# A change to a kernel

A Trainium2 kernel in raw Bass. Each change is traced through the code before it is run; then its result is given, and at the end why.

## The inputs

From the reference program:

~~~python
D_MODEL = 1024
BATCH = 1
SEQ = 2048
DEPTH = 2
HEAD_DIM = 64
SB_HEADS = 6
RET_HEADS = 6
MEM_HEADS = 4
MEM_TOKENS = 256
SB_WIDTH = SB_HEADS * HEAD_DIM
RET_WIDTH = RET_HEADS * HEAD_DIM
MEM_WIDTH = MEM_HEADS * HEAD_DIM
MIX_WIDTH = SB_WIDTH + RET_WIDTH + MEM_WIDTH
IN_WIDTH = 4 * SB_WIDTH + 4 * RET_WIDTH + 2 * MEM_WIDTH
Q_BLOCK = 128
RET_CHUNK = 128
ROPE_BASE = 10000.0
EPS = 1e-6
kernel_name = "hybrid_stickbreaking_retention_memory"
_drawn_inputs = setup_inputs
def setup_inputs(seed: int = 0) -> dict:
    key = jax.random.key(seed)
    ks = jax.random.split(key, 12)
    f32 = jnp.float32
    x = jax.random.normal(ks[0], (BATCH, SEQ, D_MODEL), f32)
    mem = jax.random.normal(ks[1], (BATCH, MEM_TOKENS, D_MODEL), f32)
    offsets = jax.random.randint(ks[2], (BATCH, 1), 0, 1024, dtype=jnp.int32)
    positions = (jnp.arange(SEQ, dtype=jnp.int32)[None, :] + offsets).astype(jnp.int32)
    norm_g = 1.0 + 0.02 * jax.random.normal(ks[3], (DEPTH, D_MODEL), f32)
    w_in = jax.random.normal(ks[4], (DEPTH, D_MODEL, IN_WIDTH), f32) * D_MODEL ** -0.5
    w_out = jax.random.normal(ks[5], (DEPTH, MIX_WIDTH, D_MODEL), f32) * MIX_WIDTH ** -0.5
    mem_norm_g = 1.0 + 0.02 * jax.random.normal(ks[6], (DEPTH, D_MODEL), f32)
    w_mem_kv = jax.random.normal(ks[7], (DEPTH, D_MODEL, 2 * MEM_WIDTH), f32) * D_MODEL ** -0.5
    mem_q_norm_g = 1.0 + 0.02 * jax.random.normal(ks[8], (DEPTH, HEAD_DIM), f32)
    mem_k_norm_g = 1.0 + 0.02 * jax.random.normal(ks[9], (DEPTH, HEAD_DIM), f32)
    ret_norm_g = 1.0 + 0.02 * jax.random.normal(ks[10], (DEPTH, RET_WIDTH), f32)
    return {"x": x, "mem": mem, "positions": positions, "norm_g": norm_g, "w_in": w_in,
            "w_out": w_out, "mem_norm_g": mem_norm_g, "w_mem_kv": w_mem_kv,
            "mem_q_norm_g": mem_q_norm_g, "mem_k_norm_g": mem_k_norm_g, "ret_norm_g": ret_norm_g}
def setup_inputs(seed=0):
    import zlib
    import numpy as np
    out = dict(_drawn_inputs(seed))
    spreads = {}
    factors = {'mem_norm_g': 8.0, 'mem_q_norm_g': 8.0, 'mem_k_norm_g': 8.0, 'ret_norm_g': 5.699}
    for name, (base, spread) in spreads.items():
        noise = np.random.default_rng([zlib.crc32(name.encode()), seed]).standard_normal(out[name].shape)
        drawn = base * np.exp(spread * noise) if base else spread * noise
        out[name] = __import__('jax').numpy.asarray(drawn.astype(out[name].dtype))
    for name, factor in factors.items():
        out[name] = (out[name] * factor).astype(out[name].dtype)
    return out
~~~

## The kernel

This version passes the check below. Parts that the changes do not touch are left out, as marked.

~~~python
from contextlib import ExitStack
import numpy as np
import concourse.bass as bass
from concourse import mybir
F32 = mybir.dt.float32
F32R = mybir.dt.float32r
I32 = mybir.dt.int32
ALU = mybir.AluOpType
ACT = mybir.ActivationFunctionType
AX = mybir.AxisListType
P = 128
D_MODEL = 1024
SEQ = 2048
DEPTH = 2
HD = 64
SB_HEADS, RET_HEADS, MEM_HEADS = 6, 6, 4
MEM_TOKENS = 256
IN_WIDTH = (4 * SB_HEADS + 4 * RET_HEADS + 2 * MEM_HEADS) * HD
EPS = 1e-6
ROPE_BASE = 10000.0
KC = D_MODEL // P
TILES = SEQ // P
SPAN = 512
SPANS = SEQ // SPAN
NBLK = IN_WIDTH // P
SBP, RETP, MEMP = SB_HEADS // 2, RET_HEADS // 2, MEM_HEADS // 2
_SB, _RET, _MEM = 0, 4 * SBP, 4 * SBP + 4 * RETP
ORDER = list(range(_SB, _SB + 2 * SBP))
RETQ = len(ORDER)
# ... lines 30 to 36 left out
GATE0 = len(ORDER)
# ... lines 38 to 41 left out
ALLP = MIXP + MEMP
C_ID, C_MASK, C_AVG = 0, P, 2 * P
# ... lines 44 to 67 left out
def wide(ap, n):
    return ap.unsqueeze(2).broadcast_to([ap.shape[0], ap.shape[1], n])
def build(nc, x, mem, positions, norm_g, w_in, w_out, mem_norm_g, w_mem_kv, mem_q_norm_g, mem_k_norm_g,
          ret_norm_g, consts, out):
    proj = nc.dram_tensor("proj", (NBLK * P, SEQ), F32, kind="Internal").ap()
    proj_lo = nc.dram_tensor("proj_lo", (RETQ * P, SEQ), F32, kind="Internal").ap()
    mixed = nc.dram_tensor("mixed", (MIXP * P, SEQ), F32, kind="Internal").ap()
    rotary = nc.dram_tensor("rotary", (2 * P, SEQ), F32, kind="Internal").ap()
    mem_k = nc.dram_tensor("mem_k", (DEPTH, P, MEMP * MEM_TOKENS), F32, kind="Internal").ap()
    mem_v = nc.dram_tensor("mem_v", (DEPTH, P, 2 * MEM_HEADS * HD), F32, kind="Internal").ap()
    x_in = x.rearrange("b s d -> (b s) d")
    x_run = out.rearrange("b s d -> (b s) d")
    with ExitStack() as ctx:
        cst = ctx.enter_context(nc.sbuf_tensor("cst", [P, C_ALL], F32))
# ... lines 82 to 87 left out
class Phase:
# ... lines 89 to 94 left out
    def sb(self, name, shape, dt=F32):
        return self.stack.enter_context(self.nc.sbuf_tensor(f"{self.name}_{name}", shape, dt))
    def ps(self, name, shape):
        return self.stack.enter_context(self.nc.psum_tensor(f"{self.name}_{name}", shape, F32))
    def sem(self, name):
        s = self.stack.enter_context(self.nc.semaphore(f"{self.name}_{name}"))
        self.sems.append(s)
        return s
    def block(self):
        return self.inner.enter_context(self.nc.Block())
    def __exit__(self, *e):
        self.inner.__exit__(*e)
        if e[0] is None:
            for s in self.sems:
                self.nc.sync.sem_clear(s)
            self.nc.all_engine_barrier()
        self.stack.__exit__(*e)
def prologue(nc, cst, x_in, x_run, mem, positions, mem_norm_g, w_mem_kv, gq, gk, consts, rotary, mem_k, mem_v):
# ... lines 113 to 118 stand in the diff
        turns = ph.sb("turns", [P, SEQ])
        rest = ph.sb("rest", [P, SEQ])
# ... lines 121 to 144 stand in the diff
            ph.sem(n) for n in ("sq_ready", "root_ready", "turned", "kv_ready", "k_turned"))
        dve, act = ph.sem("dve"), ph.sem("act")
        var_ready, rows_ready, cols_ready, kn_ready, out_ready, ang_ready = (
            ph.sem(n) for n in ("var_ready", "rows_ready", "cols_ready", "kn_ready", "out_ready", "ang_ready"))
# ... lines 149 to 183 stand in the diff
                    act_e.wait_ge(sq_ready, m)
                nc.scalar.activation(junk[:, :], m_rows[:, m, :], ACT.Square, accum_out=var[:, m:m + 1]).then_inc(sq_ready, 1)
            act_e.wait_ge(var_ready, 1)
            nc.scalar.activation(t[:, 0:MT], var[:, 0:MT], ACT.Ln).then_inc(act, 1)
            act_e.wait_ge(act, 1)
            nc.scalar.activation(y[:, 0:MT], t[:, 0:MT], ACT.Exp, scale=-0.5).then_inc(root_ready, 1)
            act_e.wait_ge(ang_ready, 1)
# ... lines 191 to 204 stand in the diff
            pe.wait_ge(rows_ready, MT)
            for c in range(KC):
                for m in range(MT):
                    k = c * MT + m
                    mm = nc.tensor.transpose(ps_t[:, k // 4, (k % 4) * P:(k % 4 + 1) * P], m_rows[:, m, c * P:(c + 1) * P],
                                             cst[:, C_ID:C_ID + P])
            mm.then_inc(turned, 1)
# ... lines 212 to 228 stand in the diff
        def _(v):
            n = [0]
            def step(ins):
                n[0] += 1
                ins.then_inc(dve, 1)
                v.wait_ge(dve, n[0])
            def newton(a, b):
                step(nc.vector.tensor_tensor(t[:, a:b], y[:, a:b], y[:, a:b], ALU.mult))
                step(nc.vector.scalar_tensor_tensor(t[:, a:b], t[:, a:b], -0.5, var[:, a:b], ALU.mult, ALU.mult))
                step(nc.vector.scalar_tensor_tensor(y[:, a:b], t[:, a:b], 1.5, y[:, a:b], ALU.add, ALU.mult))
            v.wait_ge(sq_ready, MT)
            nc.vector.tensor_scalar(var[:, 0:MT], var[:, 0:MT], 1.0 / D_MODEL, EPS, ALU.mult, ALU.add).then_inc(var_ready, 1)
            v.wait_ge(var_ready, 1)
            v.wait_ge(root_ready, 1)
# ... lines 243 to 248 stand in the diff
            step(nc.vector.tensor_scalar(ang[:, :], ang[:, :], cst[:, C_FREQ:C_FREQ + 1], None, ALU.mult))
            big = 1.5 * 2.0 ** 23
            c1, c2 = 6.28125, 0.0019340515136718750
            c3 = 2 * np.pi - c1 - c2
            for i, dst in ((0, rest), (1, turns)):
                step(nc.vector.tensor_scalar(turns[:, :], ang[:, :], float(1 / (2 * np.pi)), 0.25 if i == 0 else 0.0, ALU.mult, ALU.add))
                step(nc.vector.tensor_scalar(turns[:, :], turns[:, :], big, None, ALU.add))
                step(nc.vector.tensor_scalar(turns[:, :], turns[:, :], big, None, ALU.subtract))
                if i == 0:
                    step(nc.vector.scalar_tensor_tensor(rest[:, :], turns[:, :], -c1, ang[:, :], ALU.mult, ALU.add))
                    step(nc.vector.scalar_tensor_tensor(rest[:, :], turns[:, :], -c2, rest[:, :], ALU.mult, ALU.add))
                    step(nc.vector.scalar_tensor_tensor(rest[:, :], turns[:, :], -float(c3), rest[:, :], ALU.mult, ALU.add))
                    step(nc.vector.tensor_scalar(rest[:, :], rest[:, :], float(np.pi / 2), 3.1415925, ALU.add, ALU.min))
                    nc.vector.tensor_scalar(rest[:, :], rest[:, :], -3.1415925, None, ALU.max).then_inc(ang_ready, 1)
                else:
                    step(nc.vector.scalar_tensor_tensor(ang[:, :], turns[:, :], -c1, ang[:, :], ALU.mult, ALU.add))
# ... lines 265 to 300 stand in the diff
        h_lo = ph.sb("h_lo", [P, KC, SEQ], F32R)
        x_t = ph.sb("x_t", [P, XR, D_MODEL])
        table = x_t[:, :, :].rearrange("p (a b) n -> p a (b n)", a=2)
        junk = ph.sb("junk", [P, D_MODEL])
        hg = ph.sb("hg", [P, 2, KC, P])
        g_c = ph.sb("g_c", [P, KC])
        var, y, t, lv = (ph.sb(n, [P, TILES]) for n in ("var", "y", "t", "lv"))
        w_raw = ph.sb("w_raw", [P, 2, KC, P])
        w_hi = ph.sb("w_hi", [P, 2, KC, P], F32R)
        w_lo = ph.sb("w_lo", [P, 2, KC, P], F32R)
        stage = ph.sb("stage", [P, SPANS, SPAN])
        extra = ph.sb("extra", [P, SPANS, SPAN])
        ps_t = [ph.ps(f"ps_t{i}", [P, KC, P]) for i in range(2)]
        ps_a = [ph.ps(f"ps_a{i}", [P, SPAN]) for i in range(SPANS)]
        x_loaded = [ph.sem(f"x_loaded{i}") for i in range(XR)]
        w_loaded = [ph.sem(f"w_loaded{i}") for i in range(2)]
        g_loaded, table_loaded = ph.sem("g_loaded"), ph.sem("table_loaded")
        stored = [ph.sem(f"stored{c}") for c in range(SPANS)]
        lo_stored = [ph.sem(f"lo_stored{c}") for c in range(SPANS)]
        squared, var_ready, log_ready, root_ready, dve, x_scaled = (
            ph.sem(n) for n in ("squared", "var_ready", "log_ready", "root_ready", "dve", "x_scaled"))
        x_turned, hg_ready, hi_ready, lo_ready = (ph.sem(n) for n in ("x_turned", "hg_ready", "hi_ready", "lo_ready"))
        whi_ready, wlo_ready, acc_ready, evacuated, copied, sig_ready, rotated = (
            ph.sem(n) for n in ("whi_ready", "wlo_ready", "acc_ready", "evacuated", "copied", "sig_ready", "rotated"))
        block = ph.block()
        w_l = w_in[bass.ds(layer, 1)].rearrange("o (c p) n -> (o p) c n", p=P)
        def by_pairs(eng, body):
            for kind, n0, n1 in KINDS:
                lo, hi = n0 // 2, n1 // 2
                if lo == 0:
                    body(0, kind, False)
                    lo = 1
                if hi == PAIRS:
                    hi -= 1
# ... lines 335 to 340 stand in the diff
                if n >= 2:
                    sp.wait_ge(whi_ready, n - 1)
                    sp.wait_ge(wlo_ready, n - 1)
                b = ORDER[n]
                sp.dma_start(w_raw[:, n % 2, :, :], w_l[:, :, b * P:(b + 1) * P]).then_inc(w_loaded[n % 2], 16)
            sp.dma_start(g_c[:, :], norm_g[bass.ds(layer, 1)].rearrange("o (c p) -> (o p) c", p=P),
                         allow_slow_non_contiguous=True).then_inc(g_loaded, 16)
            for i in range(TILES):
                if i >= XR:
                    sp.wait_ge(x_turned, i - XR + 1)
                sp.dma_start(x_t[:, i % XR, :], x_run[i * P:(i + 1) * P, :]).then_inc(x_loaded[i % XR], 16)
                if i in (0, 3):
                    load_w(i // 3)
            sp.wait_ge(x_turned, TILES)
# ... lines 355 to 369 stand in the diff
            for c in range(SPANS):
                sp.wait_ge(stored[c], 16 * NBLK)
                sp.wait_ge(lo_stored[c], 16 * RETQ)
        @block.scalar
# ... lines 374 to 399 stand in the diff
                    act.wait_ge(x_loaded[i % XR], 16 * (i // XR + 1))
                    if i:
                        act.wait_ge(squared, i)
                    nc.scalar.activation(junk[:, :], x_t[:, i % XR, :], ACT.Square, accum_out=var[:, i:i + 1]).then_inc(squared, 1)
                if 0 <= i - 1 < TILES:
                    j = i - 1
                    act.wait_ge(var_ready, j + 1)
# ... lines 407 to 431 stand in the diff
                            pool.wait_ge(evacuated, n * SPANS + c + 1)
                            nc.gpsimd.tensor_tensor(stage[:, c, :], stage[:, c, :], extra[:, c, :], ALU.add).then_inc(rotated, 1)
            for j in range(TILES):
# ... lines 435 to 442 stand in the diff
            n_dve = [0]
            def step(ins):
# ... lines 445 to 479 stand in the diff
                    v.wait_ge(squared, i + 1)
                    nc.vector.tensor_scalar(var[:, i:i + 1], var[:, i:i + 1], 1.0 / D_MODEL, EPS, ALU.mult, ALU.add).then_inc(var_ready, 1)
                if 0 <= i - 1 < TILES:
                    j = i - 1
                    v.wait_ge(root_ready, j + 1)
                    v.wait_ge(var_ready, j + 1)
                    s = slice(j, j + 1)
                    step(nc.vector.tensor_tensor(t[:, s], y[:, s], y[:, s], ALU.mult))
                    step(nc.vector.scalar_tensor_tensor(t[:, s], t[:, s], -0.5, var[:, s], ALU.mult, ALU.mult))
                    step(nc.vector.scalar_tensor_tensor(y[:, s], t[:, s], 1.5, y[:, s], ALU.add, ALU.mult))
                    nc.vector.tensor_scalar(x_t[:, j % XR, :], x_t[:, j % XR, :], y[:, s], None, ALU.mult).then_inc(x_scaled, 1)
                if 0 <= i - 2 < TILES:
                    j = i - 2
                    v.wait_ge(x_turned, j + 1)
# ... lines 494 to 499 stand in the diff
            def turn(j):
                pe.wait_ge(x_scaled, j + 1)
                if j >= 2:
                    pe.wait_ge(hg_ready, j - 1)
                for k in range(KC):
                    mm = nc.tensor.transpose(ps_t[j % 2][:, k, :], x_t[:, j % XR, k * P:(k + 1) * P], cst[:, C_ID:C_ID + P])
                mm.then_inc(x_turned, 1)
            def matmuls(slot, c):
                for k in range(KC):
                    for i, (w, h) in enumerate(((w_hi, h_hi), (w_hi, h_lo), (w_lo, h_hi))):
# ... lines 510 to 530 stand in the diff
                    pe.wait_ge(wlo_ready, 2 * pair + slot + 1)
                    for c in range(SPANS):
                        pe.wait_ge(evacuated, (2 * pair + slot - 1) * SPANS + c + 1)
                        matmuls(slot, c)
class Unit:
    def __init__(self, n, t, h, lo, width, first, last):
        self.n, self.t, self.h, self.lo, self.width, self.first, self.last = n, t, h, lo, width, first, last
        self.row = t * SB_HEADS + h
def units():
    found = []
    for t in range(TILES):
        count = -(-(t + 1) * P // SPAN)
# ... lines 543 to 547 left out
def mix(nc, cst, proj, proj_lo, mixed):
    U = units()
    first = [next(u.n for u in U if u.t == t) for t in range(TILES)] + [len(U)]
# ... lines 551 to 561 left out
    def at(n, stage):
        return (n - stage,) if 0 <= n - stage < len(U) else ()
    with Phase(nc, "mix") as ph:
# ... lines 565 to 597 left out
        s = {n: ph.sem(n) for n in names}
# ... lines 599 to 603 left out
        sb_loaded = [ph.sem(f"sb_loaded{i}") for i in range(2)]
        ret_loaded = [ph.sem(f"ret_loaded{i}") for i in range(2)]
        o_stored = [ph.sem(f"o_stored{i}") for i in range(2)]
        v_loaded = [ph.sem(f"v_loaded{i}") for i in range(2)]
# ... lines 608 to 610 left out
        def _(sp):
# ... lines 612 to 617 left out
            to = mixed.rearrange("(b p) n -> p b n", p=P)
            def load(t):
                at, cols = t % 2, slice(t * P, (t + 1) * P)
                for half, of in enumerate((his, los)):
                    rows = slice(half * HD, (half + 1) * HD)
                    sp.dma_start(k_st[rows, :, cols].bitcast(F32), of[:, SB_HEADS:2 * SB_HEADS, cols]).then_inc(sb_loaded[at], 16)
                if t >= 2:
                    sp.wait_ge(z_ready, first[t - 1])
                for q, of in ((q_hi, his), (q_lo, los)):
                    for half in range(2):
                        rows = slice(half * HD, (half + 1) * HD)
                        sp.dma_start(q[rows, at, :, :].bitcast(F32), of[:, 0:SB_HEADS, cols]).then_inc(sb_loaded[at], 16)
                if t >= 2:
                    sp.wait_ge(v_turned, t - 1)
                sp.dma_start(v_in[:, at, :, :], values[:, :, cols]).then_inc(v_loaded[at], 16)
# ... lines 633 to 637 left out
                for i in range(2):
                    rows, at_cols = slice(i * HD, (i + 1) * HD), slice(i * P, (i + 1) * P)
                    sp.dma_start(q_bd[rows, at, :, at_cols], ret_q[i, :, :, cols]).then_inc(ret_loaded[at], 16)
                sp.dma_start(r_in[:, at, 0:2 * RETP, :], ret_qk[:, :, cols]).then_inc(ret_loaded[at], 16)
                sp.dma_start(r_in[:, at, 2 * RETP:3 * RETP, :], ret_v[:, :, cols]).then_inc(ret_loaded[at], 16)
            load(0)
            load(1)
            for t in range(TILES):
# ... lines 646 to 649 left out
                sp.dma_start(to[:, :, t * P:(t + 1) * P], o_t[:, t % 2, :, :]).then_inc(o_stored[t % 2], 16)
            for i in range(2):
                sp.wait_ge(o_stored[i], 16 * TILES // 2)
        @block.tensor
        def _(pe):
            def turn_v(t):
# ... lines 656 to 662 left out
                for p in range(SBP):
                    mm = nc.tensor.transpose(ps_1[:, p * P:(p + 1) * P], v_in[:, t % 2, p, :], cst[:, C_ID:C_ID + P])
                mm.then_inc(v_turned, 1)
            def turn_k(t):
                pe.wait_ge(ret_loaded[t % 2], 16 * RET_DMAS * (t // 2 + 1))
                pe.wait_ge(v_lo, min(t + 2, TILES))
                pe.wait_ge(v_hi, min(t + 2, TILES))
                if t == TILES - 1:
                    pe.wait_ge(ret_copied, t)
                for p in range(RETP):
                    mm = nc.tensor.transpose(ps_1[:, p * P:(p + 1) * P], r_in[:, t % 2, RETP + p, :], cst[:, C_ID:C_ID + P])
                mm.then_inc(k_turned, 1)
            def turn_rv(t):
                if t >= 1:
                    pe.wait_ge(state_ready, t)
                for p in range(RETP):
                    mm = nc.tensor.transpose(ps_2[:, p * P:(p + 1) * P], r_in[:, t % 2, 2 * RETP + p, :], cst[:, C_ID:C_ID + P])
                mm.then_inc(rv_turned, 1)
            def scores1(t):
                pe.wait_ge(khat_ready, t + 1)
                for p in range(2):
                    mm = nc.tensor.matmul(ps_1[:, p * 2 * P:(p + 1) * 2 * P], r_in[:, t % 2, RETP + p, :], q_bd[:, t % 2, p, :],
                                          start=True, stop=True)
                mm.then_inc(scores1_ready, 1)
# ... lines 687 to 690 left out
            def ret_out(p):
                def out(t):
                    pe.wait_ge(sc_ready, 2 * t + 2)
                    pe.wait_ge(qdec_ready, t + 1)
                    cols = slice(p * P, (p + 1) * P)
                    if t:
                        nc.tensor.matmul(ps_1[:, cols], state[:, p, :], q_dec[:, p, :], start=True, stop=False, skip_group_check=True)
                    for i in range(2):
                        rows = slice(i * HD, (i + 1) * HD)
                        mm = nc.tensor.matmul(ps_1[rows, cols], r_v[:, p * P + i * HD:p * P + (i + 1) * HD], sc[:, 2 * p + i, :],
                                              start=not t, stop=True, skip_group_check=True)
                    if p == RETP - 1:
                        mm.then_inc(out_ready, 1)
                return out
            def kv(t):
                for p in range(RETP):
                    cols = slice(p * P, (p + 1) * P)
                    mm = nc.tensor.matmul(ps_2[:, cols], k_hat[:, cols], r_v[:, cols], start=True, stop=True)
                mm.then_inc(kv_ready, 1)
# ... lines 710 to 713 left out
            for n in range(STEPS):
                for m in at(n, TURN):
# ... lines 716 to 718 left out
                    for b in range(U[m].width // P):
                        mm = nc.tensor.transpose(ps_w[m % 2][:, b * P:(b + 1) * P], w_t[:, m % W3, b * P:(b + 1) * P], cst[:, C_ID:C_ID + P])
                    mm.then_inc(w_turned, 1)
                for m in at(n, 0):
# ... lines 723 to 725 left out
                    if m >= 2:
                        pe.wait_ge(sig_ready, m - 1)
                    z, keys = ps_z[m % 2][:, 0:u.width], k_st[:, u.h, u.lo:u.lo + u.width]
                    nc.tensor.matmul(z, q_hi[:, u.t % 2, u.h, :], keys, start=True, stop=False)
                    mm = nc.tensor.matmul(z, q_lo[:, u.t % 2, u.h, :], keys, start=False, stop=not u.first)
                    if u.first:
                        mm = nc.tensor.matmul(ps_z[m % 2][:, u.width - P:u.width], eye[:, :], mask[:, :], start=False, stop=True)
                    mm.then_inc(z_ready, 1)
                for m in at(n, PV):
# ... lines 735 to 741 left out
                    for b in range(u.width // P):
                        mm = nc.tensor.matmul(ps_o[u.row % 2][:, 0:2 * P],
# ... lines 744 to 746 left out
                    mm.then_inc(pv_ready, 1)
# ... lines 748 to 750 left out
        def _(act):
            def turn_v(t):
# ... lines 753 to 755 left out
                nc.scalar.copy(v_st[:, t, :, 0, :], ps_1[:, 0:SBP * P].rearrange("p (h d) -> p h d", d=HD)).then_inc(v_hi, 1)
            def copy_rv(t):
                act.wait_ge(rv_turned, t + 1)
                if t:
                    act.wait_ge(kv_ready, t)
                nc.scalar.copy(r_v[:, :], ps_2[:, 0:RETP * P]).then_inc(rv_ready, 1)
# ... lines 762 to 901 left out
def emit(nc, cst, layer, proj, mixed, mem_k, mem_v, ret_norm_g, w_out, x_run):
    MT = MEM_TOKENS // P
    R, XR = 4, 3
    NR = RETP * P
    NVAR = NR + MEM_HEADS
# ... lines 907 to 920 left out
        var, tmp = (ph.sb(n, [P, NVAR]) for n in ("var", "tmp"))
# ... lines 922 to 940 left out
        w_loaded = [ph.sem(f"w_loaded{c}") for c in range(ALLP)]
        loaded = [ph.sem(f"loaded{i}") for i in range(R)]
        x_loaded = [ph.sem(f"x_loaded{i}") for i in range(XR)]
        stored = [ph.sem(f"stored{i}") for i in range(XR)]
# ... lines 945 to 1044 left out
            def step(ins):
                n_dve[0] += 1
                ins.then_inc(dve, 1)
                v.wait_ge(dve, n_dve[0])
# ... lines 1049 to 1165 left out
            def turn(t):
                pe.wait_ge(prob_ready, t + 1)
                for h in range(MEM_HEADS):
                    for b in range(MT):
                        mm = nc.tensor.transpose(ps_s[:, h, b * P:(b + 1) * P], prob[:, h, b * P:(b + 1) * P], cst[:, C_ID:C_ID + P])
                mm.then_inc(p_turned, 1)
# ... lines 1172 to 1226 left out
        args.append(nc.dram_tensor(name, a.shape, mybir.dt.from_np(a.dtype), kind="ExternalInput").ap())
# ... lines 1228 to 1231 left out
~~~

## The check

Each version is built for the chip and then run in the instruction-level simulator with its race detector on. The run must end, and the outputs must be finite and agree with the reference within bounds. A version can fail by a data race, a semaphore race, a deadlock, NaN or inf, wrong values, a read of memory that it has not written, or a refusal by the build. The simulator fills memory that was never written with NaN and refuses most reads of bytes that still belong to an earlier tile.

## Change 1, to the kernel above

~~~diff
--- before.py
+++ after.py
@@ -113,6 +113,7 @@
     MT = MEM_TOKENS // P
     KV = 2 * MEM_HEADS * HD
     KW = MEM_HEADS * HD
+    NV = DEPTH * MT * MEM_HEADS
     with Phase(nc, "pro") as ph:
         pos_i = ph.sb("pos_i", [P, SEQ], I32)
         ang = ph.sb("ang", [P, SEQ])
@@ -121,24 +122,23 @@
         table = ph.sb("table", [P, 2, SEQ])
         m_rows = ph.sb("m_rows", [P, MT, D_MODEL])
         junk = ph.sb("junk", [P, D_MODEL])
-        var = ph.sb("var", [P, 16])
-        y = ph.sb("y", [P, 16])
-        t = ph.sb("t", [P, 16])
+        var = ph.sb("var", [P, MT + NV])
+        y = ph.sb("y", [P, MT + NV])
+        t = ph.sb("t", [P, MT + NV])
         m_cols = ph.sb("m_cols", [P, KC, MEM_TOKENS])
         m_g = ph.sb("m_g", [P, DEPTH, KC])
-        mg_cols = ph.sb("mg_cols", [P, KC, MEM_TOKENS])
-        w_kv = ph.sb("w_kv", [P, 2, KC, KV])
+        mg_cols = ph.sb("mg_cols", [P, DEPTH, KC, MEM_TOKENS])
+        w_kv = ph.sb("w_kv", [P, DEPTH, KC, KV])
         qk_g = ph.sb("qk_g", [P, 2, DEPTH])
         g_all = ph.sb("g_all", [P, DEPTH])
-        ksq = ph.sb("ksq", [P, MT, KW])
-        kn = ph.sb("kn", [P, MT, KW])
-        k_out = ph.sb("k_out", [P, MEMP, MEM_TOKENS])
-        v_out = ph.sb("v_out", [P, MT, KW])
+        ksq = ph.sb("ksq", [P, DEPTH * MT, KW])
+        kn = ph.sb("kn", [P, DEPTH * MT, KW])
+        k_out = ph.sb("k_out", [P, DEPTH, MEMP * MEM_TOKENS])
+        v_out = ph.sb("v_out", [P, DEPTH, MT, KW])
         ps_t = ph.ps("ps_t", [P, 4, 512])
-        ps_kv = ph.ps("ps_kv", [P, MT, 512])
-        ps_k = ph.ps("ps_k", [P, MEMP, MEM_TOKENS])
-        cst_in, pos_in, mem_in, g_in = (ph.sem(n) for n in ("cst_in", "pos_in", "mem_in", "g_in"))
-        w_loaded = [ph.sem(f"w_loaded{i}") for i in range(2)]
+        ps_kv = ph.ps("ps_kv", [P, DEPTH * MT, 512])
+        cst_in, pos_in, mem_in, g_in, qk_in = (ph.sem(n) for n in ("cst_in", "pos_in", "mem_in", "g_in", "qk_in"))
+        w_loaded = [ph.sem(f"w_loaded{l}") for l in range(DEPTH)]
         x_copied, stored = ph.sem("x_copied"), ph.sem("stored")
         table_ready, table_stored = ph.sem("table_ready"), ph.sem("table_stored")
         sq_ready, root_ready, turned, kv_ready, k_turned = (
@@ -149,35 +149,37 @@
         block = ph.block()
         @block.sync
         def _(sp):
+            sp.dma_start(m_rows[:, :, :], mem[0].rearrange("(m p) d -> p m d", p=P)).then_inc(mem_in, 16)
             sp.dma_start(cst[:, :], consts).then_inc(cst_in, 16)
-            pos_rows = positions.broadcast_to([P, SEQ]) if positions.shape[0] == 1 else positions
-            sp.dma_start(pos_i[:, :], pos_rows).then_inc(pos_in, 16)
-            sp.dma_start(m_rows[:, :, :], mem[0].rearrange("(m p) d -> p m d", p=P)).then_inc(mem_in, 16)
             for l in range(DEPTH):
+                sp.dma_start(w_kv[:, l, :, :], w_mem_kv[l].rearrange("(c p) n -> p c n", p=P)).then_inc(w_loaded[l], 16)
                 sp.dma_start(m_g[:, l, :], mem_norm_g[l].rearrange("(c p) -> p c", p=P),
                              allow_slow_non_contiguous=True).then_inc(g_in, 16)
+            sp.dma_start(pos_i[:, :], positions.broadcast_to([P, SEQ])).then_inc(pos_in, 16)
+            for l in range(DEPTH):
                 for half in range(2):
                     for i, g in enumerate((gq, gk)):
                         sp.dma_start(qk_g[half * HD:(half + 1) * HD, i, l:l + 1],
-                                     g[l].rearrange("(d o) -> d o", o=1)).then_inc(g_in, 16)
-                sp.dma_start(w_kv[:, l, :, :], w_mem_kv[l].rearrange("(c p) n -> p c n", p=P)).then_inc(w_loaded[l], 16)
+                                     g[l].rearrange("(d o) -> d o", o=1)).then_inc(qk_in, 16)
             for i in range(2):
                 sp.wait_ge(table_ready, i + 1)
                 sp.dma_start(rotary[i * P:(i + 1) * P, :], table[:, i, :]).then_inc(table_stored, 16)
-            for l in range(DEPTH):
-                sp.wait_ge(out_ready, 2 * l + 2)
-                sp.dma_start(mem_k[l], k_out[:, :, :].rearrange("p a n -> p (a n)")).then_inc(stored, 16)
-                sp.dma_start(mem_v[l], v_out[:, :, :].rearrange("p a n -> p (a n)")).then_inc(stored, 16)
+            sp.wait_ge(out_ready, 1)
+            sp.dma_start(mem_v.rearrange("l p n -> p l n"), v_out[:, :, :, :].rearrange("p l m n -> p l (m n)")).then_inc(stored, 16)
+            sp.wait_ge(out_ready, DEPTH + 1)
+            sp.dma_start(mem_k.rearrange("l p n -> p l n"), k_out[:, :, :]).then_inc(stored, 16)
             sp.wait_ge(table_stored, 32)
-            sp.wait_ge(stored, 32 * DEPTH)
+            sp.wait_ge(stored, 32)
             sp.wait_ge(x_copied, 16 * 4)
         @block.gpsimd
         def _(pool):
+            pool.wait_ge(mem_in, 16)
             for i in range(4):
                 rows = slice(i * SEQ // 4, (i + 1) * SEQ // 4)
                 pool.dma_start(x_run[rows, :], x_in[rows, :]).then_inc(x_copied, 16)
         @block.scalar
         def _(act_e):
+            nc.scalar.preload_act_table_set("natural_log_exp_and_others")
             act_e.wait_ge(mem_in, 16)
             for m in range(MT):
                 if m:
@@ -191,14 +193,14 @@
             nc.scalar.activation(table[:, 0, :], rest[:, :], ACT.Sin).then_inc(table_ready, 1)
             act_e.wait_ge(ang_ready, 2)
             nc.scalar.activation(table[:, 1, :], turns[:, :], ACT.Sin, scale=cst[:, C_SIGN:C_SIGN + 1]).then_inc(table_ready, 1)
-            for l in range(DEPTH):
-                for m in range(MT):
-                    act_e.wait_ge(kv_ready, MT * l + m + 1)
-                    nc.scalar.activation(ksq[:, m, :], ps_kv[:, m, 0:KW], ACT.Square).then_inc(sq_ready, 1)
-                act_e.wait_ge(var_ready, l + 2)
-                nc.scalar.activation(t[:, 2:2 + MT * MEM_HEADS], var[:, 2:2 + MT * MEM_HEADS], ACT.Ln).then_inc(act, 1)
-                act_e.wait_ge(act, l + 2)
-                nc.scalar.activation(y[:, 2:2 + MT * MEM_HEADS], t[:, 2:2 + MT * MEM_HEADS], ACT.Exp, scale=-0.5).then_inc(root_ready, 1)
+            nc.scalar.preload_act_table_set("natural_log_exp_and_others")
+            for k in range(DEPTH * MT):
+                act_e.wait_ge(kv_ready, k + 1)
+                nc.scalar.activation(ksq[:, k, :], ps_kv[:, k, 0:KW], ACT.Square).then_inc(sq_ready, 1)
+            act_e.wait_ge(var_ready, 2)
+            nc.scalar.activation(t[:, MT:MT + NV], var[:, MT:MT + NV], ACT.Ln).then_inc(act, 1)
+            act_e.wait_ge(act, 2)
+            nc.scalar.activation(y[:, MT:MT + NV], t[:, MT:MT + NV], ACT.Exp, scale=-0.5).then_inc(root_ready, 1)
         @block.tensor
         def _(pe):
             pe.wait_ge(cst_in, 16)
@@ -212,17 +214,16 @@
             for l in range(DEPTH):
                 pe.wait_ge(cols_ready, l + 2)
                 pe.wait_ge(w_loaded[l], 16)
-                if l:
-                    pe.wait_ge(out_ready, 2 * l)
                 for m in range(MT):
                     for c in range(KC):
-                        mm = nc.tensor.matmul(ps_kv[:, m, :], mg_cols[:, c, m * P:(m + 1) * P], w_kv[:, l, c, :],
+                        mm = nc.tensor.matmul(ps_kv[:, l * MT + m, :], mg_cols[:, l, c, m * P:(m + 1) * P], w_kv[:, l, c, :],
                                               start=c == 0, stop=c == KC - 1)
                     mm.then_inc(kv_ready, 1)
-                pe.wait_ge(kn_ready, l + 1)
+            pe.wait_ge(kn_ready, 1)
+            for l in range(DEPTH):
                 for p in range(MEMP):
                     for m in range(MT):
-                        mm = nc.tensor.transpose(ps_k[:, p, m * P:(m + 1) * P], kn[:, m, p * P:(p + 1) * P],
+                        mm = nc.tensor.transpose(ps_t[:, l, (p * MT + m) * P:(p * MT + m + 1) * P], kn[:, l * MT + m, p * P:(p + 1) * P],
                                                  cst[:, C_ID:C_ID + P])
                 mm.then_inc(k_turned, 1)
         @block.vector
@@ -243,6 +244,14 @@
             newton(0, MT)
             for m in range(MT):
                 nc.vector.tensor_scalar(m_rows[:, m, :], m_rows[:, m, :], y[:, m:m + 1], None, ALU.mult).then_inc(rows_ready, 1)
+            v.wait_ge(turned, 1)
+            for j in range(4):
+                ins = nc.vector.tensor_copy(m_cols[:, 2 * j:2 * j + 2, :], ps_t[:, j, :].rearrange("p (a n) -> p a n", a=2))
+            ins.then_inc(cols_ready, 1)
+            v.wait_ge(cols_ready, 1)
+            v.wait_ge(g_in, 16 * DEPTH)
+            for l in range(DEPTH):
+                nc.vector.tensor_tensor(mg_cols[:, l, :, :], m_cols[:, :, :], wide(m_g[:, l, :], MEM_TOKENS), ALU.mult).then_inc(cols_ready, 1)
             v.wait_ge(cst_in, 16)
             v.wait_ge(pos_in, 16)
             step(nc.vector.tensor_copy(ang[:, :], pos_i[:, :]))
@@ -265,36 +274,27 @@
                     step(nc.vector.scalar_tensor_tensor(ang[:, :], turns[:, :], -c2, ang[:, :], ALU.mult, ALU.add))
                     step(nc.vector.scalar_tensor_tensor(ang[:, :], turns[:, :], -float(c3), ang[:, :], ALU.mult, ALU.add))
                     nc.vector.tensor_scalar(turns[:, :], ang[:, :], -3.1415925, 3.1415925, ALU.max, ALU.min).then_inc(ang_ready, 1)
-            v.wait_ge(turned, 1)
-            for j in range(4):
-                ins = nc.vector.tensor_copy(m_cols[:, 2 * j:2 * j + 2, :], ps_t[:, j, :].rearrange("p (a n) -> p a n", a=2))
-            ins.then_inc(cols_ready, 1)
-            v.wait_ge(cols_ready, 1)
-            v.wait_ge(g_in, 16 * 5 * DEPTH)
+            v.wait_ge(qk_in, 16 * 4 * DEPTH)
             step(nc.vector.scalar_tensor_tensor(g_all[:, :], qk_g[:, 0, :], HD ** -0.5, qk_g[:, 1, :], ALU.mult, ALU.mult))
-            a, b = 2, 2 + MT * MEM_HEADS
+            a, b = MT, MT + NV
+            v.wait_ge(sq_ready, MT + DEPTH * MT)
+            step(nc.vector.tensor_reduce(var[:, a:b], ksq[:, :, :].rearrange("p m (h d) -> p (m h) d", d=HD), AX.X, ALU.add))
+            nc.vector.tensor_scalar(var[:, a:b], var[:, a:b], 1.0 / HD, EPS, ALU.mult, ALU.add).then_inc(var_ready, 1)
+            nc.vector.tensor_copy(v_out[:, :, :, :].rearrange("p l m n -> p (l m) n"), ps_kv[:, :, KW:KV]).then_inc(out_ready, 1)
+            v.wait_ge(var_ready, 2)
+            v.wait_ge(root_ready, 2)
+            newton(a, b)
+            for k in range(DEPTH * MT):
+                ins = nc.vector.tensor_tensor(
+                    kn[:, k, :].rearrange("p (h d) -> p h d", d=HD), ps_kv[:, k, 0:KW].rearrange("p (h d) -> p h d", d=HD),
+                    wide(y[:, a + k * MEM_HEADS:a + (k + 1) * MEM_HEADS], HD), ALU.mult)
+            ins.then_inc(kn_ready, 1)
             for l in range(DEPTH):
-                if l:
-                    v.wait_ge(kv_ready, MT * l)
-                nc.vector.tensor_tensor(mg_cols[:, :, :], m_cols[:, :, :], wide(m_g[:, l, :], MEM_TOKENS), ALU.mult).then_inc(cols_ready, 1)
-                v.wait_ge(sq_ready, MT * (l + 2))
-                step(nc.vector.tensor_reduce(var[:, a:b], ksq[:, :, :].rearrange("p m (h d) -> p (m h) d", d=HD), AX.X, ALU.add))
-                nc.vector.tensor_scalar(var[:, a:b], var[:, a:b], 1.0 / HD, EPS, ALU.mult, ALU.add).then_inc(var_ready, 1)
-                v.wait_ge(var_ready, l + 2)
-                v.wait_ge(root_ready, l + 2)
-                newton(a, b)
-                if l:
-                    v.wait_ge(stored, 32 * l)
-                for m in range(MT):
-                    ins = nc.vector.tensor_tensor(
-                        kn[:, m, :].rearrange("p (h d) -> p h d", d=HD), ps_kv[:, m, 0:KW].rearrange("p (h d) -> p h d", d=HD),
-                        wide(y[:, a + m * MEM_HEADS:a + (m + 1) * MEM_HEADS], HD), ALU.mult)
-                ins.then_inc(kn_ready, 1)
-                nc.vector.tensor_copy(v_out[:, :, :], ps_kv[:, :, KW:KV]).then_inc(out_ready, 1)
                 v.wait_ge(k_turned, l + 1)
-                nc.vector.tensor_scalar(k_out[:, :, :], ps_k[:, :, :], g_all[:, l:l + 1], None, ALU.mult).then_inc(out_ready, 1)
+                nc.vector.tensor_scalar(k_out[:, l, :], ps_t[:, l, :], g_all[:, l:l + 1], None, ALU.mult).then_inc(out_ready, 1)
 def project(nc, cst, layer, x_run, norm_g, w_in, rotary, proj, proj_lo):
     XR = 4
+    EARLY = 4
     PAIRS = NBLK // 2
     with Phase(nc, "prj") as ph:
         h_hi = ph.sb("h_hi", [P, KC, SEQ], F32R)
@@ -335,6 +335,13 @@
                 with eng.Fori(lo, hi) as pair:
                     body(pair, kind, False)
             body(PAIRS - 1, KINDS[-1][0], True)
+        def early(i):
+            k = (i - 8) // 2
+            return parts(0)[k:k + 1] if i % 2 == 0 and 0 <= k < EARLY else []
+        def parts(pair):
+            if isinstance(pair, int) and pair == 0:
+                return [(slot, c, 2 * c + slot) for c in range(SPANS) for slot in range(2)]
+            return [(slot, c, (2 * pair + slot) * SPANS + c) for slot in range(2) for c in range(SPANS)]
         @block.sync
         def _(sp):
             def load_w(n):
@@ -355,15 +362,15 @@
             for i in range(2):
                 sp.dma_start(table[:, i, :], rotary[i * P:(i + 1) * P, :]).then_inc(table_loaded, 16)
             for kind, n0, n1 in KINDS:
-                for n in range(n0, n1):
-                    if 2 <= n + 1 < NBLK:
-                        load_w(n + 1)
-                    for c in range(SPANS):
-                        cols = slice(c * SPAN, (c + 1) * SPAN)
+                for pair in range(n0 // 2, n1 // 2):
+                    for slot, c, at in parts(pair):
+                        n, cols = 2 * pair + slot, slice(c * SPAN, (c + 1) * SPAN)
+                        if c == 0 and 2 <= n + 1 < NBLK:
+                            load_w(n + 1)
                         if kind == "rotate":
-                            sp.wait_ge(rotated, SPANS * (n - RETQ) + c + 1)
+                            sp.wait_ge(rotated, at - SPANS * RETQ + 1)
                         else:
-                            sp.wait_ge(evacuated, SPANS * n + c + 1)
+                            sp.wait_ge(evacuated, at + 1)
                         sp.dma_start(proj[n * P:(n + 1) * P, cols], stage[:, c, :]).then_inc(stored[c], 16)
                         if kind == "split":
                             sp.dma_start(proj_lo[n * P:(n + 1) * P, cols], extra[:, c, :]).then_inc(lo_stored[c], 16)
@@ -374,26 +381,31 @@
         def _(act):
             def w_split(pair, slot):
                 act.wait_ge(w_loaded[slot], (pair + 1) * 16)
-                if not (isinstance(pair, int) and pair == 0):
+                if isinstance(pair, int) and pair == 1 and slot == 0:
+                    act.wait_ge(acc_ready, 2 * SPANS - 1)
+                elif not (isinstance(pair, int) and pair == 0):
                     act.wait_ge(acc_ready, (2 * pair + slot - 1) * SPANS)
                 nc.scalar.copy(w_hi[:, slot, :, :], w_raw[:, slot, :, :]).then_inc(whi_ready, 1)
             def stage_free(n, c):
                 if not (isinstance(n, int) and n == 0):
                     act.wait_ge(stored[c], n * 16)
+            def evacuate(kind, n, c, at):
+                if kind == "split":
+                    act.wait_ge(acc_ready, at + 1)
+                    stage_free(n, c)
+                    nc.scalar.copy(stage[:, c, :].bitcast(F32R), ps_a[c][:, :]).then_inc(copied, 1)
+                if kind == "gate":
+                    act.wait_ge(acc_ready, at + 1)
+                    stage_free(n, c)
+                    nc.scalar.activation(stage[:, c, :], ps_a[c][:, :], ACT.Sigmoid).then_inc(sig_ready, 1)
             def blocks(pair, kind, last):
-                for slot in range(2):
-                    n = 2 * pair + slot
-                    for c in range(SPANS):
-                        if kind == "split":
-                            act.wait_ge(acc_ready, n * SPANS + c + 1)
-                            stage_free(n, c)
-                            nc.scalar.copy(stage[:, c, :].bitcast(F32R), ps_a[c][:, :]).then_inc(copied, 1)
-                        if kind == "gate":
-                            act.wait_ge(acc_ready, n * SPANS + c + 1)
-                            stage_free(n, c)
-                            nc.scalar.activation(stage[:, c, :], ps_a[c][:, :], ACT.Sigmoid).then_inc(sig_ready, 1)
-                        if c == 0 and not (last and slot == 1):
-                            w_split(pair + slot, 1 - slot)
+                first = isinstance(pair, int) and pair == 0
+                for slot, c, at in parts(pair)[EARLY if first else 0:]:
+                    evacuate(kind, 2 * pair + slot, c, at)
+                    if c == 0 and not first and not (last and slot == 1):
+                        w_split(pair + slot, 1 - slot)
+                    if first and c == SPANS - 1 and slot == 0:
+                        w_split(1, 0)
             nc.scalar.preload_act_table_set("natural_log_exp_and_others")
             for i in range(TILES + 3):
                 if i < TILES:
@@ -407,25 +419,29 @@
                     nc.scalar.activation(lv[:, j:j + 1], var[:, j:j + 1], ACT.Ln).then_inc(log_ready, 1)
                     act.wait_ge(log_ready, j + 1)
                     nc.scalar.activation(y[:, j:j + 1], lv[:, j:j + 1], ACT.Exp, scale=-0.5).then_inc(root_ready, 1)
+                for slot, c, at in early(i):
+                    evacuate("split", slot, c, at)
                 if 0 <= i - 3 < TILES:
                     j = i - 3
                     act.wait_ge(hg_ready, j + 1)
                     nc.scalar.copy(h_hi[:, :, j * P:(j + 1) * P], hg[:, j % 2, :, :]).then_inc(hi_ready, 1)
-                if i == 1:
-                    w_split(0, 0)
+                if i in (1, 2):
+                    w_split(0, i - 1)
             by_pairs(act, blocks)
         @block.gpsimd
         def _(pool):
             def w_split(pair, slot):
                 n = 2 * pair + slot
                 pool.wait_ge(whi_ready, n + 1)
-                if not (isinstance(pair, int) and pair == 0):
+                if isinstance(pair, int) and pair == 1 and slot == 0:
+                    pool.wait_ge(acc_ready, 2 * SPANS - 1)
+                elif not (isinstance(pair, int) and pair == 0):
                     pool.wait_ge(acc_ready, (n - 1) * SPANS)
                 nc.gpsimd.tensor_tensor(w_lo[:, slot, :, :], w_raw[:, slot, :, :], w_hi[:, slot, :, :], ALU.subtract).then_inc(wlo_ready, 1)
             def blocks(pair, kind, last):
                 for slot in range(2):
                     n = 2 * pair + slot
-                    if not (last and slot == 1):
+                    if not (last and slot == 1) and not (isinstance(pair, int) and pair + slot == 0):
                         w_split(pair + slot, 1 - slot)
                     if kind == "rotate":
                         for c in range(SPANS):
@@ -435,8 +451,8 @@
                 pool.wait_ge(hi_ready, j + 1)
                 nc.gpsimd.tensor_tensor(h_lo[:, :, j * P:(j + 1) * P], hg[:, j % 2, :, :], h_hi[:, :, j * P:(j + 1) * P],
                                         ALU.subtract).then_inc(lo_ready, 1)
-                if j == 0:
-                    w_split(0, 0)
+                if j in (0, 1):
+                    w_split(0, j)
             by_pairs(pool, blocks)
         @block.vector
         def _(v):
@@ -445,35 +461,35 @@
                 n_dve[0] += 1
                 ins.then_inc(dve, 1)
                 v.wait_ge(dve, n_dve[0])
+            def evacuate(kind, n, c, part):
+                a, to, other = ps_a[c], stage[:, c, :], extra[:, c, :]
+                if kind == "split":
+                    v.wait_ge(copied, part + 1)
+                    if not (isinstance(n, int) and n == 0):
+                        v.wait_ge(lo_stored[c], n * 16)
+                    nc.vector.tensor_tensor(other.bitcast(F32R), a[:, :], to.bitcast(F32R), ALU.subtract).then_inc(evacuated, 1)
+                elif kind == "rotate":
+                    cols = slice(c * SPAN, (c + 1) * SPAN)
+                    v.wait_ge(acc_ready, part + 1)
+                    v.wait_ge(table_loaded, 32)
+                    v.wait_ge(stored[c], n * 16)
+                    v.wait_ge(lo_stored[c], 16 * RETQ)
+                    nc.vector.tensor_tensor(to, a[:, :], table[:, 0, cols], ALU.mult)
+                    for q in range(4):
+                        src, dst = slice((q ^ 1) * 32, (q ^ 1) * 32 + 32), slice(q * 32, q * 32 + 32)
+                        ins = nc.vector.tensor_tensor(extra[dst, c, :], a[src, :], table[src, 1, cols], ALU.mult)
+                    ins.then_inc(evacuated, 1)
+                elif kind == "plain":
+                    v.wait_ge(acc_ready, part + 1)
+                    v.wait_ge(stored[c], n * 16)
+                    nc.vector.tensor_copy(to, a[:, :]).then_inc(evacuated, 1)
+                else:
+                    v.wait_ge(sig_ready, (n - GATE0) * SPANS + c + 1)
+                    nc.vector.tensor_tensor(to, a[:, :], to, ALU.mult).then_inc(evacuated, 1)
             def blocks(pair, kind, last):
-                for slot in range(2):
-                    n = 2 * pair + slot
-                    first = isinstance(pair, int) and n == 0
-                    for c in range(SPANS):
-                        a, to, other = ps_a[c], stage[:, c, :], extra[:, c, :]
-                        if kind == "split":
-                            v.wait_ge(copied, n * SPANS + c + 1)
-                            if not first:
-                                v.wait_ge(lo_stored[c], n * 16)
-                            nc.vector.tensor_tensor(other.bitcast(F32R), a[:, :], to.bitcast(F32R), ALU.subtract).then_inc(evacuated, 1)
-                        elif kind == "rotate":
-                            cols = slice(c * SPAN, (c + 1) * SPAN)
-                            v.wait_ge(acc_ready, n * SPANS + c + 1)
-                            v.wait_ge(table_loaded, 32)
-                            v.wait_ge(stored[c], n * 16)
-                            v.wait_ge(lo_stored[c], 16 * RETQ)
-                            nc.vector.tensor_tensor(to, a[:, :], table[:, 0, cols], ALU.mult)
-                            for q in range(4):
-                                src, dst = slice((q ^ 1) * 32, (q ^ 1) * 32 + 32), slice(q * 32, q * 32 + 32)
-                                ins = nc.vector.tensor_tensor(extra[dst, c, :], a[src, :], table[src, 1, cols], ALU.mult)
-                            ins.then_inc(evacuated, 1)
-                        elif kind == "plain":
-                            v.wait_ge(acc_ready, n * SPANS + c + 1)
-                            v.wait_ge(stored[c], n * 16)
-                            nc.vector.tensor_copy(to, a[:, :]).then_inc(evacuated, 1)
-                        else:
-                            v.wait_ge(sig_ready, (n - GATE0) * SPANS + c + 1)
-                            nc.vector.tensor_tensor(to, a[:, :], to, ALU.mult).then_inc(evacuated, 1)
+                first = isinstance(pair, int) and pair == 0
+                for slot, c, part in parts(pair)[EARLY if first else 0:]:
+                    evacuate(kind, 2 * pair + slot, c, part)
             v.wait_ge(g_loaded, 16)
             for i in range(TILES + 2):
                 if i < TILES:
@@ -494,6 +510,8 @@
                     if j >= 2:
                         v.wait_ge(lo_ready, j - 1)
                     nc.vector.tensor_tensor(hg[:, j % 2, :, :], ps_t[j % 2][:, :, :], wide(g_c[:, :], P), ALU.mult).then_inc(hg_ready, 1)
+                for slot, c, part in early(i):
+                    evacuate("split", slot, c, part)
             by_pairs(v, blocks)
         @block.tensor
         def _(pe):
@@ -510,21 +528,19 @@
                         mm = nc.tensor.matmul(ps_a[c][:, :], w[:, slot, k, :], h[:, k, c * SPAN:(c + 1) * SPAN],
                                               start=k == 0 and i == 0, stop=k == KC - 1 and i == 2)
                 mm.then_inc(acc_ready, 1)
-            for j in range(TILES // 2):
+            for j in range(6):
                 turn(j)
-            pe.wait_ge(whi_ready, 1)
-            pe.wait_ge(wlo_ready, 1)
-            for c in range(SPANS):
-                pe.wait_ge(hi_ready, 4 * c + 4)
-                pe.wait_ge(lo_ready, 4 * c + 4)
-                matmuls(0, c)
-                for j in range(TILES // 2 + 4 * c, min(TILES // 2 + 4 * c + 4, TILES)):
-                    turn(j)
             pe.wait_ge(whi_ready, 2)
             pe.wait_ge(wlo_ready, 2)
-            for c in range(SPANS):
-                pe.wait_ge(evacuated, c + 1)
-                matmuls(1, c)
+            for slot, c, at in parts(0):
+                if slot == 0:
+                    pe.wait_ge(hi_ready, 4 * c + 4)
+                    pe.wait_ge(lo_ready, 4 * c + 4)
+                else:
+                    pe.wait_ge(evacuated, at)
+                matmuls(slot, c)
+                for j in range(6 + 2 * at, min(8 + 2 * at, TILES)):
+                    turn(j)
             with pe.Fori(1, PAIRS) as pair:
                 for slot in range(2):
                     pe.wait_ge(whi_ready, 2 * pair + slot + 1)
~~~

### Trace

1. The hunks, in the diff's order.
   - Prologue setup: adds `NV = 16`. Widens `var`, `y`, `t` to 18 columns, gives `mg_cols`, `ksq`, `kn`, `k_out`, `v_out` a slot per layer, drops `ps_k`, makes `ps_kv` four banks, adds `qk_in`.
   - Prologue sync and gpsimd: reorders the loads, merges the `mem_k` and `mem_v` stores, and makes the x copy wait on `mem_in`.
   - Prologue scalar, tensor, vector: both layers' key norm is done in one batch, the key transposes land in `ps_t[:, l]`, and the m_cols work moves ahead of the angles.
   - `project` helpers: `EARLY = 4`, `early(i)`, and `parts(pair)`, which interleaves slots for pair 0.
   - `project` sync: stores follow `parts`.
   - `project` scalar, gpsimd, vector: evacuation of the first four parts moves into the tile loop, and w_split timing changes.
   - `project` tensor: six turns first, then pair-0 matmuls interleaved with the remaining turns.

2. Prologue PSUM. `ps_t` is `[P, 4, 512]` fp32, four banks, and `ps_kv` is `[P, 4, 512]`, four banks: eight in all, which is the whole PSUM of 16 KiB a partition. Does reusing `ps_t` overwrite unread m_cols data? The key transposes follow `pe.wait_ge(kn_ready, 1)`. That increment follows, on VectorE, `v.wait_ge(cols_ready, 1)` after the four copies out of `ps_t`. For p=1, m=1 the columns are 384:512, inside bank l. VectorE reads bank 0 only after `k_turned` 1, while PE may be writing bank 1: different banks. Closed.

3. Prologue `ps_kv` sharing. ACT squares bank k after `kv_ready` k+1, with PE then in bank k+1. VectorE touches `ps_kv` first in the `v_out` copy, after `v.wait_ge(sq_ready, MT + DEPTH * MT)` = 6, which is all two row squares plus four key squares. No engine pair meets in one bank.

4. Prologue counts.
   - `cols_ready`: 1 from the copy, 2 and 3 from the two layers. PE waits l+2 = 2, 3.
   - `g_in`: two DMAs, wait 32. `qk_in`: eight DMAs, wait 16·4·2 = 128. Both are full totals, so two DMAs sharing a semaphore cause no partial pass.
   - `out_ready`: `v_out` makes 1, the two `k_out` writes make 3. SP waits 1, then `DEPTH + 1` = 3.
   - `stored`: two DMAs, wait 32.
   - `var_ready`, `act`, `root_ready`: each reaches 2 and is awaited at 2.

   Shapes: `ksq` viewed as `[P, 16, 64]` reduces to `var[:, 2:18]`. `y[:, 2+4k:6+4k]` widens to `[P, 4, 64]`. `k_out[:, l, :]` and `ps_t[:, l, :]` are both `[P, 512]`, with column order p·256 + m·128. These agree.

5. Prologue cycles. VectorE waits `turned`, PE waits `rows_ready` 2 from an earlier VectorE line; ACT's second batch waits `kv_ready`, which needs only `cols_ready` and `w_loaded`. No cycle. The SBUF growth is about 8 KiB in `mg_cols` plus a few KiB elsewhere in a phase far below `project`'s size; no sum is needed.

6. `project`, pair 0 order. `parts(0)` is (0,c0,0), (1,c0,1), (0,c1,2), (1,c1,3), (0,c2,4), (1,c2,5), (0,c3,6), (1,c3,7). `early(8)`, `early(10)`, `early(12)`, `early(14)` give parts 0, 1, 2, 3. PE turns tiles 0–5, does part 0, turns 6 and 7, does part 1 after `evacuated` 1, turns 8 and 9, does part 2 after `hi_ready` 8, and so on.

7. Weights for slot 1. PE now waits `whi_ready` 2 and `wlo_ready` 2 before part 0. SP issues `load_w(1)` at i=3, before its first `x_turned` wait. ACT splits at i=2, Pool at j=1. Satisfied.

8. First trip, i=8. Can part 0 drain? PE needs `hi_ready` 4 (ACT at i=6) and `lo_ready` 4; `acc_ready` becomes 1. VectorE at i=8 needs `x_turned` 7, which is turn(6), after part 0, with `x_scaled` 7 from i=7. ACT's early copy waits `acc_ready` 1, and `stage_free(0, 0)` skips its wait because n is 0. `copied` 1 and `evacuated` 1 follow. Trip 8 closes.

9. Trip i=9. ACT copies hi for j=6 after `hg_ready` 7, from VectorE i=8. VectorE gets `x_turned` 8 from turn(7). PE passes `evacuated` 1, runs part 1, `acc_ready` = 2, then turn(8) with `x_scaled` 9. Closes.

10. Trip i=10. ACT squares tile 10 and makes y[9], so `root_ready` = 10. It then runs `early(10)`, which is `evacuate("split", 1, 0, 1)`. `act.wait_ge(acc_ready, 2)` passes. Next `stage_free(1, 0)`: n is 1, so it executes `act.wait_ge(stored[c], n * 16)`, that is `stored[0] >= 16`. Who raises `stored[0]`? Only `sp.dma_start(proj[n * P:(n + 1) * P, cols], stage[:, c, :]).then_inc(stored[c], 16)`, in SP's loop over KINDS.

11. Can SP reach that store while ACT stands at i=10? SP runs its program in order, and ahead of the store loop stand the whole tile-load loop and `sp.wait_ge(x_turned, TILES)`, i.e. 16. With ACT blocked:
   - ACT has not issued its hi copy for j=7, which follows `early(10)`, so `hi_ready` stays 7.
   - VectorE at i=10 scales tile 9 (`x_scaled` 10), makes hg for tile 8, then stands in `v.wait_ge(copied, part + 1)` = 2, an increment behind ACT's blocked wait.
   - PE completes turn(9), `x_turned` = 10, then stands at part 2 in `pe.wait_ge(hi_ready, 4 * c + 4)` = 8.
   - SP at tile 14 waits `x_turned` 11.
   
   Every waiter depends on ACT, and ACT depends on SP. In the old order ACT evacuated only after its tile loop, so a `stored` wait never stood in front of the tile work that SP's `x_turned` wait needs. The moved wait now does.

12. Could another queue supply the store? SP's body is printed from the loads through the final `stored` waits, and no other printed line increments `stored`. The parts of slot 0 need no store, but parts 1 and 3 (slot 1, c0 and c1) do. VectorE's own `lo_stored[0] >= 16` for part 1 has the same source and would block likewise.

13. Remaining places, briefly. The w_split wait for pair 1, slot 0, `acc_ready >= 7`, matches part 6, the last slot-0 use. SP's `evacuated >= at + 1` matches the interleaved order. The aliasing `table` load still sits behind `x_turned` 16. No data race shows before the stall.

14. Forecast: the prologue should finish cleanly, and the first `project` should stop at tile step 10. ACT waits there for `stored[0]` = 16 while SP waits for turns that need ACT. The cycle does not depend on timing, so it holds on every schedule: a deadlock.

Verdict before the run: it deadlocks (chance of passing: 3 in 100).

### Result

The version deadlocked.

~~~text
DeadlockException: Deadlock detected!
simulate(): machine quiescent with 16 timeline(s) still parked — deadlock:
  core 0 I-1255: parked on SemWait { wait: SyncWait { sync_type: semaphore, id: 148, ant_name: Some("prj_hi_ready"), wait_mode: sem_ge_imm, wait_value: Some(8), wait_reg: None }, receive_overhead_ns: 35 }
  core 0 I-1573: parked on SemWait { wait: SyncWait { sync_type: semaphore, id: 154, ant_name: Some("prj_copied"), wait_mode: sem_ge_imm, wait_value: Some(2), wait_reg: None }, receive_overhead_ns: 11 }
  core 0 I-2119: parked on SemWait { wait: SyncWait { sync_type: semaphore, id: 148, ant_name: Some("prj_hi_ready"), wait_mode: sem_ge_imm, wait_value: Some(8), wait_reg: None }, receive_overhead_ns: 12 }
  core 0 I-370: parked on SemWait { wait: SyncWait { sync_type: semaphore, id: 146, ant_name: Some("prj_x_turned"), wait_mode: sem_ge_imm, wait_value: Some(11), wait_reg: None }, receive_overhead_ns: 0 }
[cut]
~~~

## Trying a fix

Steps 10 to 12 found this fault. The message shows the same waits: `prj_hi_ready` 8, `prj_copied` 2 and `prj_x_turned` 11; its cut part likely holds the wait for `stored[0]`. A repair must issue the early parts' stores, both halves, inside SP's tile loop.

~~~diff
--- before.py
+++ after.py
@@ -351,4 +351,15 @@
                 b = ORDER[n]
                 sp.dma_start(w_raw[:, n % 2, :, :], w_l[:, :, b * P:(b + 1) * P]).then_inc(w_loaded[n % 2], 16)
+            def store(kind, n, c, at):
+                cols = slice(c * SPAN, (c + 1) * SPAN)
+                if c == 0 and 2 <= n + 1 < NBLK:
+                    load_w(n + 1)
+                if kind == "rotate":
+                    sp.wait_ge(rotated, at - SPANS * RETQ + 1)
+                else:
+                    sp.wait_ge(evacuated, at + 1)
+                sp.dma_start(proj[n * P:(n + 1) * P, cols], stage[:, c, :]).then_inc(stored[c], 16)
+                if kind == "split":
+                    sp.dma_start(proj_lo[n * P:(n + 1) * P, cols], extra[:, c, :]).then_inc(lo_stored[c], 16)
             sp.dma_start(g_c[:, :], norm_g[bass.ds(layer, 1)].rearrange("o (c p) -> (o p) c", p=P),
                          allow_slow_non_contiguous=True).then_inc(g_loaded, 16)
@@ -359,4 +370,6 @@
                 if i in (0, 3):
                     load_w(i // 3)
+                for slot, c, at in early(i):
+                    store("split", slot, c, at)
             sp.wait_ge(x_turned, TILES)
             for i in range(2):
@@ -364,15 +377,6 @@
             for kind, n0, n1 in KINDS:
                 for pair in range(n0 // 2, n1 // 2):
-                    for slot, c, at in parts(pair):
-                        n, cols = 2 * pair + slot, slice(c * SPAN, (c + 1) * SPAN)
-                        if c == 0 and 2 <= n + 1 < NBLK:
-                            load_w(n + 1)
-                        if kind == "rotate":
-                            sp.wait_ge(rotated, at - SPANS * RETQ + 1)
-                        else:
-                            sp.wait_ge(evacuated, at + 1)
-                        sp.dma_start(proj[n * P:(n + 1) * P, cols], stage[:, c, :]).then_inc(stored[c], 16)
-                        if kind == "split":
-                            sp.dma_start(proj_lo[n * P:(n + 1) * P, cols], extra[:, c, :]).then_inc(lo_stored[c], 16)
+                    for slot, c, at in parts(pair)[EARLY if pair == 0 else 0:]:
+                        store(kind, 2 * pair + slot, c, at)
             for c in range(SPANS):
                 sp.wait_ge(stored[c], 16 * NBLK)
~~~

SP now stores parts 0 to 3 after loading tiles 8, 10, 12 and 14. Each `evacuated` wait needs only tiles already loaded, and part 1 finds `stored[0]` and `lo_stored[0]` at 16. `load_w(2)` moves into the tile loop and needs only `whi_ready` and `wlo_ready` 1. Parts 4 to 7 stay after `x_turned` 16, so totals are unchanged. The remaining risk is a race or second fault hidden behind the stall. Chance of passing: 88 in 100.

The patched version passed the check.

The run confirms that the stall is gone and that no race shows in the simulator; the patched version was not run on a chip. It cures the cycle and keeps the early evacuation. "must issue the early parts' stores" claims too much: inside the loop only parts 0 and 2 are needed, for parts 1 and 3. The patch also holds the loads of tiles 9, 11, 13 and 15 behind `evacuated` 1 to 4.

## Why change 1 failed

The rule comes from the code: an engine's waits run in program order, so a wait cannot stand ahead of work that its own setter needs. Before the change, ACT and VectorE evacuated only after their tile loops, so SP could pass `sp.wait_ge(x_turned, TILES)` first. The semaphore cycle is in the program itself, so a chip would hang too (not run); the Trainium skill's page on debugging hangs lists an unsatisfiable set of waits as a usual cause.

The trace in hindsight. Steps 10 and 11 decided it, and both hold. Step 12's claim about `stored` holds within `project`; the prologue's `stored` is a separate semaphore. Its remark on `lo_stored[0]` holds too: VectorE would have met the same cycle, and the patched version moves both stores together. ACT's parked line is not in the printed part, so its wait is read from the code. Step 3 is inexact where it puts PE in bank k+1 while ACT squares bank k: PE does not wait for the squares and may be further on or done. It has left bank k for good by then, so the step's conclusion stands. The passing run agrees with the conclusions of steps 2 to 5 on the prologue and of step 13 on the later counts, in the simulator.

To carry over. When evacuations are moved forward into a load loop, check whether their buffer-free waits are set by an engine whose stores still come after that loop, and run the counts to the first reuse of a buffer.
